# A change to a kernel

A Trainium2 kernel in raw Bass. Each change is traced through the code before it is run; then its result is given, and at the end why.

## The inputs

From the reference program:

~~~python
D_MODEL = 1024
BATCH = 1
SEQ = 512
DEPTH = 2
DEC_BATCH = 8
DEC_SEQ = 4
PAST_LEN = 1024
PAGE_SIZE = 128
HEAD_DIM = 64
N_HEADS_A = 8
N_KV_A = 2
KV_REP = N_HEADS_A // N_KV_A
WINDOW = 128
ROT_DIM = HEAD_DIM // 4
ROPE_THETA = 500000.0
ATTN_SCALE = HEAD_DIM ** -0.5
NEG_INF = -1e30
N_HEADS_B = 4
DK_B = 128
DV_B = 128
HGRN_CHUNK = 64
N_B_LAYERS = (DEPTH + 1) // 2
CONV_W = 31
N_KEYS = 128
N_EXPERTS = N_KEYS * N_KEYS
PEER_HEADS = 8
PEER_TOPK = 16
PEER_DKH = 128
PEER_BLOCK = 256
NORM_EPS = 1e-6
QA = N_HEADS_A * HEAD_DIM
KVA = N_KV_A * HEAD_DIM
QB = N_HEADS_B * DK_B
VB = N_HEADS_B * DV_B
IN0_SPLITS = (QA, QA + KVA, QA + 2 * KVA, QA + 2 * KVA + QB, QA + 2 * KVA + 2 * QB, QA + 2 * KVA + 2 * QB + VB)
IN0_WIDTH = QA + 2 * KVA + 2 * QB + 2 * VB
MIX0_WIDTH = QA + VB
kernel_name = 'hybrid_swa_hgrn2_conformer_peer_step'
_drawn_inputs = setup_inputs
def setup_inputs(seed: int = 0) -> dict:
    key = jax.random.key(seed)
    ks = jax.random.split(key, 26)
    f32 = jnp.float32
    nrm = lambda k, shape, scale: jax.random.normal(k, shape, f32) * scale
    return {
        'x_prompt': nrm(ks[0], (BATCH, SEQ, D_MODEL), 1.0),
        'x_sample': nrm(ks[1], (DEC_BATCH, DEC_SEQ, D_MODEL), 1.0),
        'cache_swa_k': nrm(ks[2], (DEC_BATCH, WINDOW, N_KV_A, HEAD_DIM), 1.0),
        'cache_swa_v': nrm(ks[3], (DEC_BATCH, WINDOW, N_KV_A, HEAD_DIM), 1.0),
        'state_hgrn': nrm(ks[4], (DEC_BATCH, N_HEADS_B, DK_B, DV_B), 0.5),
        'state_conv': nrm(ks[5], (DEC_BATCH, CONV_W - 1, D_MODEL), 0.5),
        'norm_mix_g': 1.0 + nrm(ks[6], (DEPTH, D_MODEL), 0.05),
        'norm_ffn_g': 1.0 + nrm(ks[7], (DEPTH, D_MODEL), 0.05),
        'w_in0': nrm(ks[8], (D_MODEL, IN0_WIDTH), D_MODEL ** -0.5),
        'attn_q_norm_g': 1.0 + nrm(ks[9], (HEAD_DIM,), 0.05),
        'attn_k_norm_g': 1.0 + nrm(ks[10], (HEAD_DIM,), 0.05),
        'attn_sinks': nrm(ks[11], (N_HEADS_A,), 0.5),
        'hgrn_lb': nrm(ks[12], (N_B_LAYERS + 1, QB), 0.5),
        'hgrn_o_norm_g': 1.0 + nrm(ks[13], (DV_B,), 0.05),
        'w_out0': nrm(ks[14], (MIX0_WIDTH, D_MODEL), MIX0_WIDTH ** -0.5),
        'conv_w_pw1': nrm(ks[15], (D_MODEL, 2 * D_MODEL), D_MODEL ** -0.5),
        'conv_b_pw1': nrm(ks[16], (2 * D_MODEL,), 0.02),
        'conv_w_dw': nrm(ks[17], (CONV_W, D_MODEL), CONV_W ** -0.5),
        'conv_b_dw': nrm(ks[18], (D_MODEL,), 0.02),
        'conv_ln_g': 1.0 + nrm(ks[19], (D_MODEL,), 0.05),
        'conv_ln_b': nrm(ks[20], (D_MODEL,), 0.02),
        'conv_w_pw2': nrm(ks[21], (D_MODEL, D_MODEL), D_MODEL ** -0.5),
        'peer_w_q': nrm(ks[22], (DEPTH, D_MODEL, PEER_HEADS * 2 * PEER_DKH), D_MODEL ** -0.5),
        'peer_keys': nrm(ks[23], (DEPTH, PEER_HEADS, 2, N_KEYS, PEER_DKH), PEER_DKH ** -0.5),
        'peer_u': nrm(ks[24], (DEPTH, N_EXPERTS, D_MODEL), D_MODEL ** -0.5),
        'peer_v': nrm(ks[25], (DEPTH, N_EXPERTS, D_MODEL), PEER_HEADS ** -0.5),
    }
def setup_inputs(seed=0):
    import zlib
    import numpy as np
    out = dict(_drawn_inputs(seed))
    spreads = {}
    factors = {'attn_sinks': 4.58, 'conv_b_pw1': 2.703, 'conv_ln_b': 3.026}
    for name, (base, spread) in spreads.items():
        noise = np.random.default_rng([zlib.crc32(name.encode()), seed]).standard_normal(out[name].shape)
        drawn = base * np.exp(spread * noise) if base else spread * noise
        out[name] = __import__('jax').numpy.asarray(drawn.astype(out[name].dtype))
    for name, factor in factors.items():
        out[name] = (out[name] * factor).astype(out[name].dtype)
    return out
~~~

## The kernel

This version passes the check below. Parts that the changes do not touch are left out, as marked.

~~~python
from contextlib import ExitStack
import concourse.bass as bass
from concourse import mybir
F32 = mybir.dt.float32
F32R = mybir.dt.float32r
U32 = mybir.dt.uint32
ALU = mybir.AluOpType
ACT = mybir.ActivationFunctionType
X = mybir.AxisListType.X
P = 128
D = 1024
KC = D // P
NP, NS, SB, ST = 512, 32, 8, 4
# ... lines 14 to 18 left out
HD, WIN = 64, 128
HPEER, TOPK, NKEY = 8, 16, 128
NBLK = NP // P
CW = 31
SCALE = HD ** -0.5
CONV_DVE, CONV_PE = ((0, 1), (2, 3), (4, 5)), (6, 7)
NDIAG = 33
ND, NDB = 384, 3
DENSE, LONE = (0, 1, 2), (4, 3)
NPART = 15
# ... lines 29 to 33 left out
T_EXP = [46, 342]
N_EXP = 256
# ... lines 36 to 44 left out
AHEAD, FRONT = 48, 24
ASLOT = 3
def expert_order():
    out = [(0, e) for e in range(AHEAD)]
    kept = NKEY - AHEAD
    n = 0
    for p in range(kept):
        out.append((0, AHEAD + p))
        if (p + 1) * AHEAD // kept > n:
            out.append((1, n))
            n += 1
        if p >= 2:
            out.append((1, AHEAD + p - 2))
    out += [(1, e) for e in range(n, AHEAD)] + [(1, NKEY - 2), (1, NKEY - 1)]
    return out
EXPERT_ORDER = [(i, v, e) for i, (v, e) in enumerate(expert_order())]
POS_U = {e: i for i, v, e in EXPERT_ORDER if not v}
POS_V = {e: i for i, v, e in EXPERT_ORDER if v}
V_ORDER = [e for i, v, e in EXPERT_ORDER if v]
V_SEQ = {e: v for v, e in enumerate(V_ORDER)}
def tile_at(i):
    return EXPERT_ORDER[i] if 0 <= i < N_EXP else (i, None, None)
def ready_by(i):
    return min(N_EXP, i + (4 if i < AHEAD + 4 else 5))
TILES_AFTER = [0] * (ND // 8)
for _g in range(ND // 8):
    if _g < 32:
# ... lines 72 to 78 stand in the diff
def row_of(i):
    if i < ROWS4 + P:
        return (4, 0, i) if i < ROWS4 else (3, 0, i - ROWS4)
    i -= ROWS4 + P
    return (4, 1, i) if i < ROWS4 else (3, 1, i - ROWS4)
def rows_by(step):
    return max(0, step - AHEAD + 1) * N_ROWS // (N_EXP - AHEAD)
def raw_buffer(t):
    for t0 in T_EXP:
        if t0 <= t < t0 + N_EXP:
            return (t - t0) % 4
    return t % 2
def ring_slot(t):
    for t0 in T_EXP:
        if t0 <= t < t0 + AHEAD:
            return (t - t0) % AHEAD_SLOTS
        if t0 <= t < t0 + N_EXP:
            return (t - t0) % SLOTS
    return t % SLOTS
RAW_BEFORE, RAW_COUNT, SLOT_BEFORE = [], [], []
_last, _n, _held = [None] * 4, [0] * 4, [None] * SLOTS
for _t in range(N_TILES):
    _b, _s = raw_buffer(_t), ring_slot(_t)
# ... lines 102 to 122 left out
CC = {"ident": (0, 128), "ones": (128, 128), "iota": (256, 128), "quad": (384, NS)}
# ... lines 124 to 128 left out
def build(nc, xT, stream, utab, vtab, params, consts, mconsts, reset, keysT, kcacheT, vcache, kvcache_n, state_h, convT,
          yT, kwin_p, vwin_p, hs_p, cb_p, kwin_s, vwin_s, hs_s, cb_s):
    ctx = ExitStack()
    with ctx:
        def sb(name, shape, dt=F32, where=ctx):
            return where.enter_context(nc.sbuf_tensor(name, shape, dt))
        def sem(name):
            return ctx.enter_context(nc.semaphore(name))
# ... lines 137 to 149 left out
        ident, ones, iota = cc("ident"), cc("ones"), cc("iota")
# ... lines 151 to 204 left out
        with ExitStack() as z:
            with ExitStack() as zz:
                hf_peer = sb("hf_peer", [P, KC, NT], F32, zz)
            with ExitStack() as zz:
                oh2 = sb("oh2", [P, 2, 8, P], F32, zz)
                oh1 = sb("oh1", [P, 2, 8, P], F32, zz)
            sb("ohpad", [P, KC * NT], F32, z)
            with ExitStack() as zz:
                keys = sb("keys", [P, 16, P], F32, zz)
                qh = sb("qh", [P, 2, NT], F32, zz)
                sc2 = sb("sc2", [P, 4, P], F32, zz)
            with ExitStack() as zz:
                ga = sb("ga", [P, ASLOT, ND], F32, zz)
                pick = sb("pick", [P, 3, 16, NCAND], F32, zz)
            sb("keypad", [P, 16 * P + 2 * NT + 5 * P], F32, z)
            sv = sb("sv", [P, NTILE, 16, 16], F32, z)
            si = sb("si", [P, NTILE, 16, 16], U32, z)
            sif = sb("sif", [P, 16, 16], F32, z)
            cand = sb("cand", [P, 8, NCAND], F32, z)
            cand2 = sb("cand2", [P, 8, NCAND], F32, z)
            cidx = sb("cidx", [P, 8, NCAND], F32, z)
            fv = sb("fv", [P, 8, 16], F32, z)
            fi = sb("fi", [P, 8, 16], U32, z)
            pos = sb("pos", [P, 8, 16], F32, z)
            eidx = sb("eidx", [P, 8, 16], F32, z)
# ... lines 230 to 236 stand in the diff
            gt = sb("gt", [P, GSLOT, ND], F32, z)
            sb("gapad", [P, KC * NT + ASLOT * ND - 2 * WSLOT * ND - GSLOT * ND], F32, z)
            with ExitStack() as zz:
                rows = sb("rows", [P, ROW_SLOTS, D], F32, zz)
            with ExitStack() as zz:
                ysb = sb("ysb", [P, NDB, D], F32, zz)
            sb("rowpad", [P, ROW_SLOTS * D], F32, z)
            gv = sb("gv", [P, ASLOT, ND], F32, z)
            acc = {b: sb(f"acc{b}", [P, D], F32, z) for b in LONE}
            av = {b: sb(f"av{b}", [P, P], F32, z) for b in LONE}
            wv = {b: sb(f"wv{b}", [P, P], F32, z) for b in LONE}
            at_lone = 14700
            sb("lonepad", [P, at_lone - KC * NT - ROW_SLOTS * D - 2 * ASLOT * ND - 2048 - 4 * P], F32, z)
            htok = {b: sb(f"htok{b}", [P, D], F32, z) for b in LONE}
            gidx = {b: sb(f"gidx{b}", [P, P if b == 3 else ROWS4], U32, z) for b in LONE}
            glone = {b: sb(f"glone{b}", [P, P if b == 3 else ROWS4], F32, z) for b in LONE}
            raw_more = [sb(f"raw{i}", [P, D], F32, z) for i in range(2, 4)]
# ... lines 254 to 264 left out
        PA, PB = psum[0:2], psum[2:4]
# ... lines 266 to 270 left out
        gdram = nc.dram_tensor("gate_matrix", [2, ND // 64, P, NKEY, 64], F32, kind="Internal").ap()
        adram = nc.dram_tensor("units_ahead", [2, AHEAD, P, ND], F32, kind="Internal").ap()
        s_gm = sem("gate_tokens_done")
# ... lines 274 to 290 left out
        s_lo = sem("lo_ready")
# ... lines 292 to 305 left out
        A = nc.scalar
# ... lines 307 to 310 left out
            def done(self, ins):
                self.n += 1
                ins.then_inc(self.s, 1)
            def sync(self):
                self.eng.wait_ge(self.s, self.n)
# ... lines 316 to 320 left out
        def _(sp):
            sp.dma_start(xt[:], xT.rearrange("(k p) n -> p k n", p=P)).then_inc(s_x, 16)
            def load(t):
                b = raw_buffer(t)
                if RAW_BEFORE[t] is not None:
                    sp.wait_ge(s_lo, RAW_BEFORE[t] + 1)
                sp.dma_start(raw[b][:], stream[t if t < T_EXP[0] else t - 128]).then_inc(s_raw[b], 16)
            def load_expert(l, i):
                t = T_EXP[l] + i
                b = raw_buffer(t)
                _, is_v, e = EXPERT_ORDER[i]
                if RAW_BEFORE[t] is not None:
                    sp.wait_ge(s_lo, RAW_BEFORE[t] + 1)
# ... lines 334 to 337 left out
            def write_gates(l, h):
                sp.wait_ge(s_gs, (ND // 8) * l + 8 * h + 8)
# ... lines 340 to 345 left out
            def load_gate(l, v):
# ... lines 347 to 351 left out
                if e < AHEAD:
                    if e >= ASLOT:
                        sp.wait_ge(s_wl, NKEY * l + V_SEQ[e - ASLOT] + 1)
                    sp.wait_ge(s_asp[e % ASLOT], 16 * ((AHEAD // ASLOT) * l + e // ASLOT + 1))
                    sp.dma_start(gv[:, e % ASLOT, :], adram[l, e]).then_inc(s_ald[e % ASLOT], 16)
            def experts(l):
                for i in range(7):
                    load_expert(l, i)
                for i in range(N_EXP):
                    if i == AHEAD - 2:
                        sp.wait_ge(s_gm, (ND // 8) * (l + 1))
                        for b in range(2):
                            sp.wait_ge(s_gw[b], 16 * (ND // 64) * (l + 1))
                    if i >= AHEAD - 2 and tile_at(i + 4)[1]:
                        load_gate(l, V_SEQ[tile_at(i + 4)[2]])
                    if 1 <= i <= AHEAD:
                        write_units(l, i - 1)
                    if i + 7 < N_EXP:
                        load_expert(l, i + 7)
                    for h in range(ND // 64):
                        if i == TILES_BEFORE[8 * h + 7] - 1:
                            write_gates(l, h)
            for t in range(T_EXP[0]):
                load(t)
            experts(0)
            for t in range(T_PW1, T_EXP[1]):
# ... lines 378 to 414 left out
        s_at = sem("tile_scores_done")
        s_am = sem("tile_scores_masked")
        s_oc = sem("chunk_out_done")
        s_oce = sem("tile_out_evacuated")
        s_kv = sem("chunk_kv_done")
        s_S = sem("state_updated")
        s_sl = [sem(f"sample_state_loaded{i}") for i in range(4)]
        s_so = [sem(f"sample_state_stored{i}") for i in range(4)]
        s_hsp = sem("prompt_state_stored")
        s_hsq = sem("head_squares_ready")
        s_hs = sem("head_sum_done")
        s_hr = sem("head_root_ready")
        s_mixf = sem("mixer_out_ready")
        s_sc = sem("key_scores_done")
        s_scf = sem("key_scores_read")
        s_gx = sem("gate_shifted")
        s_ge = sem("gate_exp_ready")
# ... lines 432 to 439 stand in the diff
        s_row = [sem(f"row{i}_loaded") for i in range(ROW_SLOTS)]
        s_rd = sem("row_consumed")
        s_ag = sem("lone_gelu_ready")
        s_wv = sem("lone_weights_ready")
        s_wh = sem("gated_hi_ready")
        s_yev = sem("expert_out_read")
        s_ydv = sem("expert_out_read_by_dve")
        s_yt = sem("expert_out_transposed")
        s_ya = sem("expert_out_added")
        s_sg = sem("glu_sigmoid_ready")
        s_u = sem("glu_ready")
        s_dg = sem("tap_diagonal_ready")
        s_dgu = sem("tap_diagonal_used")
        s_cvp = [sem(f"conv_done{k}") for k in range(KC)]
        s_ms = sem("mean_sum_done")
        s_cen = sem("centered")
        s_csq = sem("centered_squares_ready")
# ... lines 457 to 478 left out
        def _(pe):
# ... lines 480 to 489 left out
            def proj(t, first=False, event=None):
                pe.wait_ge(s_lo, t + 1)
                for k in range(KC):
                    if first:
                        pe.wait_ge(s_hl, 8 * H_EVENT[event] + k + 1)
                    for i, (w, h) in enumerate(((ring_hi, hh), (ring_hi, hl), (ring_lo, hh))):
                        for a in range(2):
                            m = T.matmul(PA[t % 2][:, a, 0:HALF], w[:, ring_slot(t), k * P:(k + 1) * P],
# ... lines 498 to 669 left out
            def choice(l, n):
# ... lines 671 to 673 left out
                else:
                    pe.wait_ge(s_slT, NDB * l + n)
# ... lines 676 to 679 left out
            def gate_group(l, g):
                e = (ND // 8) * l + g
                pe.wait_ge(s_oh, e + 1)
                pe.wait_ge(s_oha, e + 1)
# ... lines 684 to 687 left out
                for i in range(8):
                    m = T.matmul(PA[e % 2][:, i // 4, (i % 4) * P:(i % 4 + 1) * P],
                                 oh2[:, e % 2, i, :], oh1[:, e % 2, i, :], start=True, stop=True)
                m.then_inc(s_gm, 1)
            def experts(l):
                t0, b_e = T_EXP[l], NKEY * l
                def units(e):
                    t = t0 + POS_U[e]
                    pe.wait_ge(s_lo, t + 1)
# ... lines 697 to 700 left out
                    for k in range(KC):
                        for i, (w, h) in enumerate(((ring_hi, hh), (ring_hi, hl), (ring_lo, hh))):
                            m = T.matmul(PB[1][:, (e + 1) % 2, 0:ND], w[:, ring_slot(t), k * P:(k + 1) * P],
                                         h[:, k, 0:ND], start=(k == 0 and i == 0), stop=(k == KC - 1 and i == 2))
                    m.then_inc(s_used, 1)
                def values(e):
                    t, v_n = t0 + POS_V[e], V_SEQ[e]
                    pe.wait_ge(s_lo, t + 1)
                    pe.wait_ge(s_wl, b_e + v_n + 1)
                    for c in range(NDB):
                        for i, (w, v) in enumerate(((wh, ring_hi), (wh, ring_lo), (wl, ring_hi))):
                            for a in range(2):
                                m = T.matmul(psum[c][:, a, :], w[:, v_n % WSLOT, c * P:(c + 1) * P],
                                             v[:, ring_slot(t), 512 * a:512 * a + 512],
                                             start=(v_n == 0 and i == 0), stop=(v_n == NKEY - 1 and i == 2))
                    m.then_inc(s_used, 1)
                for i in range(FRONT - 1):
                    units(i)
                choice(l, 0)
                units(FRONT - 1)
                i = FRONT
                for g in range(ND // 8):
                    gate_group(l, g)
                    for m in range(TILES_AFTER[g]):
# ... lines 725 to 728 left out
                for i in range(i, AHEAD):
                    units(i)
                pe.wait_ge(s_gs, (ND // 8) * (l + 1))
                pe.wait_ge(s_slT, NDB * (l + 1))
                for i, is_v, e in EXPERT_ORDER[AHEAD:]:
# ... lines 734 to 745 left out
                for k in range(KC):
# ... lines 747 to 749 left out
                    for c in range(NDB):
# ... lines 751 to 840 left out
        def _(act):
            ch = Chain(act, s_a)
            def hi(t):
                b = raw_buffer(t)
# ... lines 845 to 847 left out
                A.activation(ring_hi[:, ring_slot(t), :], raw[b][:], ACT.Copy).then_inc(s_hi, 1)
            def norm(n):
# ... lines 850 to 855 left out
                A.activation(tok2(root[:, :]), both(SUMS[n]), ACT.Sqrt, bias=eps, scale=1.0 / D)\
                    .then_inc(s_root, 1)
                for k in range(KC):
                    act.wait_ge(s_hf, 8 * n + k + 1)
                    A.activation(hh[:, k, :], HF[n][:, k, :], ACT.Copy).then_inc(s_hh, 1)
            def evac(t, out, fn=ACT.Copy):
                act.wait_ge(s_used, t + 1)
                A.activation(tok2(out), both(PA[t % 2]), fn).then_inc(s_ev, 1)
            def attn_exp(u):
                b = u % 2
                act.wait_ge(s_nm, u + 1)
                for g in range(2):
                    ch.done(A.activation(sm[b][:, g, :], sm[b][:, g, :], ACT.Exp, bias=st8[:, b, 2 + g:3 + g],
                                         accum_out=st8[:, b, 6 + g:7 + g]))
                A.activation(st8[:, b, 8:10], st8[:, b, 4:6], ACT.Exp).then_inc(s_pe, 1)
            def attn_pT(u):
                act.wait_ge(s_t, u + 1)
                if u >= 2:
                    act.wait_ge(s_o, u - 1)
                A.activation(pT[u % 2], PB[1][:, 0, :].rearrange("p (a q) -> p a q", a=4), ACT.Copy)\
                    .then_inc(s_pt, 1)
            def attn_out(u):
                blk, j = divmod(u, 4)
# ... lines 879 to 884 stand in the diff
                    t = T_WQ[l] + i
                    if i >= 2:
                        act.wait_ge(s_sc, N_WQ * l + i - 1)
                    if t + LOOK < T_WQ[l] + N_WQ:
                        hi(t + LOOK)
                    evac(t, qh[:, i % 2, :])
                for i, b in enumerate((3, 4)):
                    act.wait_ge(s_ht, 2 * l + i + 1)
                    A.activation(htok[b].rearrange("p (a n) -> p a n", a=2), PA[i][:, :, :], ACT.Copy)\
                        .then_inc(s_hx, 1)
                for i in range(3):
                    hi(T_EXP[l] + i)
            def select_exp(l, i):
                H = HEADS[(LONE + DENSE)[i]]
                act.wait_ge(s_gx, NTILE * l + i + 1)
                A.activation(sel[:, 2, 0:H, :], r16[:, 0:H, :], ACT.Exp).then_inc(s_ge, 1)
            def experts(l):
                t0, b_e = T_EXP[l], NKEY * l
                def gelu(e):
                    act.wait_ge(s_used, t0 + POS_U[e] + 1)
                    n = e // ASLOT
                    if e >= AHEAD + ASLOT:
                        act.wait_ge(s_wl, b_e + V_SEQ[e - ASLOT] + 1)
                    elif e >= ASLOT or l:
                        act.wait_ge(s_asp[e % ASLOT], 16 * ((AHEAD // ASLOT) * l + n))
                    A.activation(ga[:, e % ASLOT, :], PB[1][:, (e + 1) % 2, 0:ND], ACT.Gelu).then_inc(s_ga, 1)
                def gated_hi(v):
                    e = V_ORDER[v]
                    act.wait_ge(s_w, b_e + v + 1)
                    if v >= WSLOT:
                        act.wait_ge(s_used, t0 + POS_V[V_ORDER[v - WSLOT]] + 1)
                    src = gv if e < AHEAD else ga
                    A.activation(wh[:, v % WSLOT, :], src[:, e % ASLOT, :], ACT.Copy).then_inc(s_wh, 1)
                def tile_step(i):
                    for j in range(ready_by(i - 1) if i else 3, ready_by(i)):
                        if j >= AHEAD + AHEAD_SLOTS and j < AHEAD + SLOTS:
                            for b in range(2):
                                act.wait_ge(s_gw[b], 16 * (ND // 64) * (l + 1))
                        hi(t0 + j)
                    if i in EXP_BEFORE:
                        select_exp(l, EXP_BEFORE[i])
                    if i and not tile_at(i - 1)[1]:
                        gelu(tile_at(i - 1)[2])
                    if i >= AHEAD - 2 and tile_at(i + 2)[1]:
                        gated_hi(V_SEQ[tile_at(i + 2)[2]])
                def stage_group(n, q):
                    e = (ND // 8) * l + n * 16 + q
                    act.wait_ge(s_gm, e + 1)
                    if q % 8 == 0:
                        h = 2 * n + q // 8
                        for b in range(2):
                            if h:
                                act.wait_ge(s_gw[b], 16 * ((ND // 64) * l + h))
                            m = A.activation(stage[:, 64 * b:64 * b + 64, 0:8].rearrange("p k t -> p t k"),
                                             PA[e % 2][:, :, :].rearrange("p a (t k) -> p (a t) k", t=4)
                                             [:, :, 64 * b:64 * b + 64], ACT.Copy)
                        m.then_inc(s_gs, 1)
                    else:
                        c = 8 * (q % 8)
                        A.activation(stage[:, :, c:c + 8].rearrange("p k t -> p t k"),
                                     PA[e % 2][:, :, :].rearrange("p a (t k) -> p (a t) k", t=4), ACT.Copy)\
                            .then_inc(s_gs, 1)
                for i in range(FRONT):
# ... lines 948 to 956 stand in the diff
                        for m in range(TILES_AFTER[16 * n + q]):
                            tile_step(TILES_BEFORE[16 * n + q] + m)
                for i in range(TILES_BEFORE[-1], N_EXP):
                    tile_step(i)
                    for b, at in ((4, 80), (3, 156)):
                        if i == at:
                            w = P if b == 3 else ROWS4
                            act.wait_ge(s_rd, N_ROWS * l + (ROWS4 if b == 4 else ROWS4 + P))
                            A.activation(av[b][:, 0:w], av[b][:, 0:w], ACT.Gelu).then_inc(s_ag, 1)
                act.wait_ge(s_used, t0 + N_EXP)
                act.wait_ge(s_rd, N_ROWS * (l + 1))
                for c in (0, 2):
                    A.activation(ysb[:, c, :].rearrange("p (a n) -> p a n", a=2), psum[c][:, :, :], ACT.Copy)\
                        .then_inc(s_yev, 1)
            act.dma_start(par[:], params).then_inc(s_par, 16)
            act.dma_start(con[:], consts).then_inc(s_par, 16)
            act.dma_start(mc[:], mconsts).then_inc(s_mc, 16)
# ... lines 974 to 980 left out
            for m in range(N_IN):
                if m + LOOK < N_IN:
                    hi(m + LOOK)
                if m < 5:
# ... lines 985 to 987 left out
                    ch.done(A.activation(tok2(zq[:, m, :]), both(PA[m % 2]), ACT.Copy))
# ... lines 989 to 997 left out
                if 1 <= m <= 5:
# ... lines 999 to 1001 left out
                    A.activation(tok2(rt), both(PB[0]), ACT.Sqrt, bias=eps, scale=1.0 / HD).then_inc(s_qroot, 1)
                if m == 7:
                    act.wait_ge(s_vt, 1)
                    A.activation(vtok[:, 1:5, :], PB[0][:, 0, :].rearrange("p (b f) -> p b f", b=4), ACT.Copy)\
                        .then_inc(s_vev, 1)
                    ch.done(A.activation(kvo[:, 0, :], PB[0][:, 1, 0:P], ACT.Copy))
                    A.activation(kvo[0:NS, 1:3, :],
                                 PB[0][0:NS, 1, P:3 * P].rearrange("p (i f) -> p i f", i=2), ACT.Copy)\
# ... lines 1010 to 1027 left out
            A.activation(hK[:, :, :], gates[:, 0:4, :], ACT.Sigmoid, scale=-1.0).then_inc(s_ha, 1)
# ... lines 1029 to 1031 left out
            A.activation(vnew[:, :, :], PA[0][0:ST, :, :].rearrange("p a (b f) -> p (a b) f", b=4), ACT.Copy)\
                .then_inc(s_dv, 1)
            act.wait_ge(s_dnm, 1)
            for c in range(2):
                ch.done(A.activation(pd[:, c, :], pd[:, c, :], ACT.Exp, bias=st8[:, 0, 2 + c:3 + c],
# ... lines 1037 to 1039 left out
            ch.done(A.activation(pdT[:, :, :], PB[1][:, 0, 0:2 * P].rearrange("p (c q) -> p c q", c=2), ACT.Copy))
            ch.sync()
            act.wait_ge(s_dv, 1)
            A.activation(pdN[:, :, :], PB[1][0:ST, 0, 2 * P:4 * P].rearrange("p (c q) -> p c q", c=2), ACT.Copy)\
                .then_inc(s_dpt, 1)
            act.wait_ge(s_do, 1)
            for g in range(2):
                r = slice(64 * g, 64 * g + 64)
                o = PB[1][r, 1, 0:256].rearrange("p (b g r t) -> p g r b t", b=8, g=2, r=4)[:, g]
                A.activation(zq[r, 0:4, NP:NT].rearrange("p r (b t) -> p r b t", b=8), o, ACT.Copy)\
# ... lines 1050 to 1055 left out
            A.activation(hT2[:, :, :], hT1[:, :, :], ACT.Exp, scale=-1.0).then_inc(s_ha, 1)
# ... lines 1057 to 1066 left out
            A.activation(small[:, 1:2], small[:, 0:1], ACT.Copy).then_inc(s_ha, 1)
            act.wait_ge(s_dend, 2)
            for h in range(4):
                A.activation(hh[:, h, :], zq[:, h, :], ACT.Copy).then_inc(s_hh, 1)
            def tile_out(b):
                R = ROWS[b]
                act.wait_ge(s_oc, CPT * (b + 1))
                A.activation(hO[:, :, b * P:b * P + R],
                             PB[0][:, b % 2, :].rearrange("p (h t) -> p h t", h=4)[:, :, 0:R], ACT.Copy)\
# ... lines 1076 to 1081 left out
            def head_root(i, h):
                a, b = HPART[i]
                act.wait_ge(s_hs, 4 * i + h + 1)
                A.activation(hQ1[:, h, a:b], PA[1][:, h % 2, 0:b - a], ACT.Sqrt, bias=eps, scale=1.0 / P)\
                    .then_inc(s_hr, 1)
            for s in range(NCH):
                b, c = divmod(s, CPT)
                R = ROWS[b]
                if c == 0:
# ... lines 1091 to 1093 left out
                    A.activation(vt[b % 2][0:R, :, :],
                                 PA[b % 2][0:R, 1, :].rearrange("p (h f) -> p h f", h=4), ACT.Copy)\
# ... lines 1096 to 1098 left out
                A.activation(km[s % 2][0:R, :, :], PA[b % 2][0:R, 0, :].rearrange("p (h f) -> p h f", h=4),
                             ACT.Copy, scale=mcc("rows" if b < NBLK else "rows_s")[0:R, c:c + 1])\
# ... lines 1101 to 1113 left out
            for h in range(4):
                act.wait_ge(s_mixf, 4 + h + 1)
                A.activation(hh[:, 4 + h, :], hO[:, h, :], ACT.Copy).then_inc(s_hh, 1)
# ... lines 1117 to 1129 left out
            for i in range(16):
                if T_PW1 + LOOK + i < T_PW2 + KC:
                    hi(T_PW1 + LOOK + i)
                if i % 2:
# ... lines 1134 to 1137 left out
                    A.activation(tok2(sg[:, m % 2, :]), both(PA[(T_PW1 + i) % 2]), ACT.Sigmoid,
                                 bias=pc("b1", 8 + m)).then_inc(s_sg, 1)
                if i == 7 or i == 15:
                    for d in (range(0, NDIAG) if i == 7 else range(NDIAG, CW * len(CONV_PE))):
                        if d >= NDIAG:
                            act.wait_ge(s_dgu, d - NDIAG + 1)
                        A.activation(diag[:, d % NDIAG, :], ident, ACT.Copy,
                                     scale=pc("wdw", CW * CONV_PE[d // CW] + d % CW)).then_inc(s_dg, 1)
            for n, k in enumerate(CONV_PE):
                act.wait_ge(s_dgu, CW * (n + 1))
                ch.done(A.activation(cv[:, k, 0:NP], PCV[n][:, 0, 0:NP], ACT.Identity, bias=pc("bdw", k)))
                A.activation(cv[:, k, NP:NT], PCV[n][:, 1, 0:NS], ACT.Identity, bias=pc("bdw", k))\
# ... lines 1150 to 1158 left out
            A.activation(tok2(root[:, :]), both(PB[1]), ACT.Sqrt, bias=eps, scale=1.0 / D).then_inc(s_cr, 1)
            for k in range(KC):
                act.wait_ge(s_ln, k + 1)
                A.activation(cv[:, k, :], cv[:, k, :], ACT.Silu, bias=pc("lnb", k)).then_inc(s_si, 1)
            for k in range(KC):
                act.wait_ge(s_si, k + 1)
                A.activation(hh[:, k, :], cv[:, k, :], ACT.Copy).then_inc(s_hh, 1)
# ... lines 1166 to 1176 left out
        def _(dve):
# ... lines 1178 to 1246 left out
            def select(l, i, part):
# ... lines 1248 to 1253 left out
                if part == 0:
# ... lines 1255 to 1268 left out
                elif part == 1:
                    for h in range(H):
                        ch.done(V.max(fv[:, h, 0:8], cand[:, h, :]))
                elif part == 2:
# ... lines 1273 to 1276 left out
                elif part == 3:
                    for h in range(H):
                        ch.done(V.max(fv[:, h, 8:16], cand2[:, h, :]))
                elif part == 4:
                    if done >= 1:
                        dve.wait_ge(s_ge, done)
                    if i >= 3:
                        dve.wait_ge(s_selT, NDB * l + i - 2)
                    elif i == 0 and l:
                        dve.wait_ge(s_selT, NDB * l)
# ... lines 1287 to 1290 left out
                elif part == 5:
                    ch.done(V.tensor_copy(pos[:, 0:H, :], fi[:, 0:H, :]))
                elif part in (6, 9, 12):
                    h0 = part - 6
                    w = min(3, H - h0)
                    if w > 0:
                        ch.done(V.tensor_tensor(
# ... lines 1298 to 1300 left out
                            iota[:, 0:NCAND].unsqueeze(1).to_broadcast([P, 16 * w, NCAND]), ALU.is_equal))
                elif part in (7, 10, 13):
                    h0 = part - 7
# ... lines 1304 to 1308 left out
                else:
                    h0 = part - 8
# ... lines 1311 to 1313 left out
                if part == NPART - 1:
# ... lines 1315 to 1322 left out
                                                0.5 / NKEY - 0.5, ALU.mult, ALU.add))
                        ch.step(V.tensor_scalar(sel[:, 0, :, :], sel[:, 0, :, :], 12582912.0, -12582912.0,
                                                ALU.add, ALU.add))
                        ch.done(V.scalar_tensor_tensor(out=sel[:, 1, :, :], in0=sel[:, 0, :, :],
                                                       scalar=-float(NKEY), in1=eidx[:, :, :],
                                                       op0=ALU.mult, op1=ALU.add))
                    else:
                        V.tensor_scalar(gidx[n][:, :].rearrange("p (h r) -> p h r", h=H), eidx[:, 0:H, :],
                                        float(l * NKEY * P), None, ALU.add).then_inc(s_gi, 1)
                    ch.sync()
                    V.memset(small[:, 5:6], 0.0).then_inc(s_sel, 1)
            def onehots(l, n, q):
                e = (ND // 8) * l + n * 16 + q
                if q == 0:
                    dve.wait_ge(s_slT, NDB * l + n + 1)
                    if n == 0:
                        dve.wait_ge(s_ht, 2 * (l + 1))
                if n * 16 + q >= 2:
# ... lines 1341 to 1354 stand in the diff
                def low(t):
                    dve.wait_ge(s_hi, t + 1)
                    V.tensor_tensor(ring_lo[:, ring_slot(t), :], raw[raw_buffer(t)][:],
                                    ring_hi[:, ring_slot(t), :].bitcast(F32), ALU.subtract).then_inc(s_lo, 1)
                def gate(v):
                    e = V_ORDER[v]
                    src = gv if e < AHEAD else ga
                    if e < AHEAD:
                        dve.wait_ge(s_ald[e % ASLOT], 16 * ((AHEAD // ASLOT) * l + e // ASLOT + 1))
                    else:
                        dve.wait_ge(s_ga, b_e + e + 1)
                    dve.wait_ge(s_gld[v % GSLOT], 16 * ((NKEY // GSLOT) * l + v // GSLOT + 1))
                    V.tensor_tensor(src[:, e % ASLOT, :], src[:, e % ASLOT, :], gt[:, v % GSLOT, :], ALU.mult)\
                        .then_inc(s_w, 1)
                def gated_lo(v):
                    e = V_ORDER[v]
                    src = gv if e < AHEAD else ga
# ... lines 1372 to 1374 left out
                def row(i):
                    b, is_v, j = row_of(i)
                    slot = (N_ROWS * l + i) % ROW_SLOTS
                    n = (N_ROWS * l + i) // ROW_SLOTS + 1
                    if is_v and j == 0:
                        w = P if b == 3 else ROWS4
                        dve.wait_ge(s_ag, 2 * l + (1 if b == 4 else 2))
                        V.tensor_tensor(wv[b][:, 0:w], av[b][:, 0:w], glone[b][:, :], ALU.mult).then_inc(s_wv, 1)
                        dve.wait_ge(s_wv, 2 * l + (1 if b == 4 else 2))
                    dve.wait_ge(s_row[slot], 16 * n)
                    if not is_v:
                        V.tensor_tensor_reduce(out=rows[:, slot, :], in0=rows[:, slot, :], in1=htok[b][:, :], scale=1.0,
                                               scalar=0.0, op0=ALU.mult, op1=ALU.add,
                                               accum_out=av[b][:, j:j + 1]).then_inc(s_rd, 1)
                    elif j == 0:
                        V.tensor_scalar(acc[b][:, :], rows[:, slot, :], wv[b][:, 0:1], None, ALU.mult)\
                            .then_inc(s_rd, 1)
                    else:
# ... lines 1393 to 1411 stand in the diff
                        row(n_row)
                        n_row += 1
                    if i >= AHEAD - 3 and tile_at(i + 3)[1]:
                        gate(V_SEQ[tile_at(i + 3)[2]])
                dve.wait_ge(s_used, t0 + N_EXP)
                dve.wait_ge(s_rd, N_ROWS * (l + 1))
                V.tensor_copy(ysb[:, 1, :].rearrange("p (a n) -> p a n", a=2), psum[1][:, :, :]).then_inc(s_ydv, 1)
                dve.wait_ge(s_yt, (KC + 1) * l + 1)
                V.tensor_tensor(xt[:, :, NP:NT], xt[:, :, NP:NT],
                                PB[1][:, 0, 0:NS * KC].rearrange("p (k t) -> p k t", k=KC), ALU.add).then_inc(s_ya, 1)
                for k in range(KC):
                    dve.wait_ge(s_yt, (KC + 1) * l + k + 2)
                    V.tensor_tensor(xt[:, k, 0:NP], xt[:, k, 0:NP], y_bank(k), ALU.add).then_inc(s_ya, 1)
            V.memset(small[:], 0.0).then_inc(s_v, 1)
            ch.n += 1
            ch.sync()
            V.memset(small[:, 0:1], EPS).then_inc(s_eps, 1)
# ... lines 1429 to 1504 left out
            def views(a, i=None):
                out = []
                for h in range(4):
                    for lo, hi_, C in ((0, NP, 16), (NP, NT, ST)):
                        v = a[:, h, lo:hi_].rearrange("p (c t) -> p c t", t=C)
                        if i is not None:
                            m = (C // 2 - 1) if i == "mid" else C - 1
                            v = v[:, :, m:m + 1].to_broadcast([P, (hi_ - lo) // C, C])
# ... lines 1513 to 1584 left out
            def residual(t0, base):
                for i in range(KC):
                    dve.wait_ge(s_used, t0 + i + 1)
                    V.tensor_tensor(tok2(xt[:, i, :]), tok2(xt[:, i, :]), both(PA[(t0 + i) % 2]), ALU.add)\
# ... lines 1589 to 1639 left out
            dve.wait_ge(s_cr, 1)
            ch.step(V.reciprocal(root[:, :], root[:, :]))
            for k in range(KC):
                V.scalar_tensor_tensor(out=cv[:, k, :], in0=cv[:, k, :], scalar=pc("lng", k), in1=root[:, :],
                                       op0=ALU.mult, op1=ALU.mult).then_inc(s_ln, 1)
            for k in range(KC):
                dve.wait_ge(s_si, k + 1)
            lo_parts([cv[:, k, :] for k in range(KC)], "ln")
            residual(T_PW2, 8)
            retrieval(1)
            experts(1)
        @block.gpsimd
        def _(pool):
            def lo(t, slot, buf):
                pool.wait_ge(s_hi, t + 1)
                nc.gpsimd.tensor_tensor(ring_lo[:, slot, :], raw[buf][:], ring_hi[:, slot, :].bitcast(F32),
                                        ALU.subtract).then_inc(s_lo, 1)
# ... lines 1657 to 1671 stand in the diff
                    b, is_v, j = row_of(i)
                    if i == 0:
                        pool.wait_ge(s_gi, 2 * (l + 1))
                        pool.wait_ge(s_gm, (ND // 8) * (l + 1))
                        pool.wait_ge(s_gs, (ND // 8) * (l + 1))
                    if i >= ROW_SLOTS:
                        pool.wait_ge(s_rd, g - ROW_SLOTS + 1)
                    nc.gpsimd.indirect_dma_start(
                        out=rows[:, g % ROW_SLOTS, :], out_offset=None, in_=vtab if is_v else utab,
                        in_offset=bass.IndirectOffsetOnAxis(ap=gidx[b][:, j:j + 1], axis=0))\
                        .then_inc(s_row[g % ROW_SLOTS], 16)
            lo_run(0, N_IN)
            pool.wait_ge(s_used, N_IN)
            pool.dma_start(kcat[:, :, 0:WIN], kcacheT).then_inc(s_dload, 16)
            pool.dma_start(vcat[:, :, :], vcache).then_inc(s_dload, 16)
            pool.wait_ge(s_qr, 5)
            pool.dma_start(resm, reset).then_inc(s_reset, 16)
            pool.wait_ge(s_o, 16)
            def load_state(b):
                pool.dma_start(Ssm[b % 4], state_h[b].rearrange("h k v -> k h v")).then_inc(s_sl[b % 4], 16)
            for b in range(4):
                load_state(b)
            for b in range(SB):
                pool.wait_ge(s_S, 2 + NPC + b)
                pool.dma_start(hs_s[b].rearrange("h k v -> k h v"), Ssm[b % 4]).then_inc(s_so[b % 4], 16)
                if 1 <= b <= SB - 4:
                    pool.wait_ge(s_so[(b - 1) % 4], 16)
                    load_state(b + 3)
            pool.dma_start(hs_p.rearrange("h k v -> k h v"), Sb[NPC % 2]).then_inc(s_hsp, 16)
            for i in range(4):
                pool.wait_ge(s_so[i], 16 * (SB // 4))
            pool.wait_ge(s_hsp, 16)
            lo_run(T_OUT, T_OUT + N_OUT)
# ... lines 1705 to 1711 stand in the diff
            pool.wait_ge(s_used, T_EXP[0] + N_EXP)
            for k in range(KC):
                pool.dma_start(us[:, k, :, 0:CW - 1], convT[k * P:(k + 1) * P]).then_inc(s_conv, 16)
            lo_run(T_PW1, T_PW2)
            lo_run(T_PW2, T_PW2 + KC)
            pool.wait_ge(s_res, 9)
# ... lines 1718 to 1724 stand in the diff
def kernel(**inputs):
    import numpy as np
    import concourse.bacc as _bacc
    from concourse import mybir as _mybir
    from concourse.bass_utils import run_bass_kernel_spmd as _run
    i = {k: np.asarray(v) for k, v in inputs.items()}
    f32 = np.float32
    def chan(v, w=1):
        return v.reshape(-1, P).T
    def tiles(w):
        return w.reshape(KC, P, -1, P).transpose(2, 1, 0, 3).reshape(-1, P, D)
    order = [h for j in range(4) for h in (j, 4 + j)]
    w_in = i["w_in0"]
    q = w_in[:, 0:512].reshape(D, 8, HD)[:, order].reshape(D, 512)
    k, v = w_in[:, 512:640], w_in[:, 640:768]
    qb, fb, ib, gb = (w_in[:, 768 + 512 * n:768 + 512 * (n + 1)] for n in range(4))
    w_out = i["w_out0"]
    wo = np.concatenate([w_out[0:512].reshape(8, HD, D)[order].reshape(512, D), w_out[512:]], 0)
    pw1 = i["conv_w_pw1"].reshape(D, 2, KC, P).transpose(0, 2, 1, 3).reshape(D, 2 * D)
    parts = [tiles(x) for x in (q, k, v, fb, qb, gb, ib, wo, i["peer_w_q"][0])]
    def unit_tiles(l):
        return i["peer_u"][l].reshape(NKEY, P, KC, P).transpose(0, 3, 2, 1).reshape(NKEY, P, D)
    parts.append(unit_tiles(0))
    parts += [tiles(pw1), tiles(i["conv_w_pw2"]), tiles(i["peer_w_q"][1])]
    parts.append(unit_tiles(1))
    stream = np.concatenate(parts, 0)
# ... lines 1751 to 1779 left out
    dist = qi + WIN - ki
    ok = (dist >= 0) & (dist < WIN)
    mcn[:, 256:512] = np.where(ok, 0.0, -1e30)
    mcn[:, 512:768] = np.where(ok & (ki >= WIN), 0.0, -1e30)
    dist = (WIN + r[:, None] % ST) - np.arange(WIN + ST)[None, :]
    mcn[:, 768:900] = np.where((dist >= 0) & (dist < WIN), 0.0, -1e30)
# ... lines 1786 to 1825 left out
~~~

## The check

Each version is built for the chip and then run in the instruction-level simulator with its race detector on. The run must end, and the outputs must be finite and agree with the reference within bounds. A version can fail by a data race, a semaphore race, a deadlock, NaN or inf, wrong values, a read of memory that it has not written, or a refusal by the build. The simulator fills memory that was never written with NaN and refuses most reads of bytes that still belong to an earlier tile. The race detector takes semaphore waits and drains, with what follows from them, as order. Queue order serves between TensorE's matmuls and transposes, except in the row-tile case below; on another engine it does not order a compute instruction's write after an earlier compute instruction's read, whatever the distance. It also counts as data races, when nothing orders them, two engines on one PSUM bank and 32-partition quadrant, reads included; two matmuls from different row tiles of one tiling mode into one bank and quadrant; and two Pool instructions in which different Q7 cores both read or both write the same 16 partitions, the cores being counted from each operand's start partition. A wait on an engine's compute instruction covers its earlier compute instructions. Most reads of SBUF or PSUM bytes last written under another tensor's name are refused, padding included.

## Change 1, to the kernel above

~~~diff
--- before.py
+++ after.py
@@ -72,7 +72,10 @@
         TILES_AFTER[_g] = {1: 1, 3: 1, 5: 1, 7: 2}.get(_g % 8, 0)
 TILES_AFTER[39] = 2
 TILES_BEFORE = [FRONT + sum(TILES_AFTER[:_g]) for _g in range(ND // 8)]
-EXP_BEFORE = {3: 0, 8: 1, 19: 2}
+SEL_QUANTA = [(0, (0,)), (0, (1, 2, 3, 4, 5)), (0, (6, 7, 8, 9, 10, 11, 12, 13, 14))] + [
+    (i, parts) for i in (1, 2) for parts in ((0,), (1, 2), (3, 4, 5), (6, 7), (8,), (9, 10), (11,), (12, 13), (14,))]
+EXP_BEFORE = {2: 0, 6: 1, 15: 2}
+ACT_OH = 3
 ROW_SLOTS = 5
 ROWS4 = 32
 N_ROWS = 2 * (ROWS4 + P)
@@ -230,7 +233,8 @@
             r16 = sb("r16", [P, 8, 16], F32, z)
             r8 = sb("r8", [P, 2, 8], F32, z)
             sel = sb("sel", [P, 3, 8, 16], F32, z)
-            slT = sb("slT", [P, 2, 3, P], F32, z)
+            slT = sb("slT", [P, 2, 4, P], F32, z)
+            dist = sb("dist", [P, ACT_OH, P], F32, z)
         with ExitStack() as z:
             wh = sb("wh", [P, WSLOT, ND], F32R, z)
             wl = sb("wl", [P, WSLOT, ND], F32R, z)
@@ -432,8 +436,8 @@
         s_sel = sem("selection_ready")
         s_selT = sem("selection_transposed")
         s_slT = sem("selection_T_ready")
-        s_oh = sem("key1_onehots_ready")
-        s_oha = sem("key2_onehots_ready")
+        s_oh = sem("dve_onehots_ready")
+        s_oha = sem("act_onehots_ready")
         s_ht = sem("lone_tokens_transposed")
         s_hx = sem("lone_tokens_ready")
         s_gi = sem("row_numbers_ready")
@@ -879,6 +883,22 @@
                 act.wait_ge(s_o, u + 1)
                 A.activation(zq[:, j, blk * P:(blk + 1) * P], PB[1][:, 1, 0:P], ACT.Copy)\
                     .then_inc(s_oe, 1)
+            def onehots(l, n, q):
+                e = (ND // 8) * l + n * 16 + q
+                if n * 16 + q >= 2:
+                    act.wait_ge(s_gm, e - 1)
+                if e:
+                    act.wait_ge(s_oha, e)
+                for j in range(ACT_OH):
+                    c = 8 * q + j
+                    ch.done(A.activation(dist[:, j, :], iota, ACT.Abs, scale=-1.0,
+                                         bias=slT[:, n % 2, 0, c:c + 1]))
+                ch.sync()
+                for j in range(ACT_OH):
+                    c = 8 * q + j
+                    m = A.activation(oh1[:, e % 2, j, :], dist[:, j, :], ACT.Relu,
+                                     scale=slT[:, n % 2, 3, c:c + 1], bias=slT[:, n % 2, 2, c:c + 1])
+                m.then_inc(s_oha, 1)
             def retrieval(l):
                 norm(1 if l == 0 else 3)
                 for i in range(N_WQ):
@@ -948,9 +968,16 @@
                     tile_step(i)
                 for n in DENSE:
                     act.wait_ge(s_selT, NDB * l + n + 1)
-                    A.activation(slT[:, n % 2, :, :], PB[0][:, 0, 0:3 * P].rearrange("p (i r) -> p i r", i=3),
-                                 ACT.Copy).then_inc(s_slT, 1)
+                    ch.done(A.activation(slT[:, n % 2, 0:3, :], PB[0][:, 0, 0:3 * P].rearrange("p (i r) -> p i r", i=3),
+                                         ACT.Copy))
+                    ch.sync()
+                    A.activation(slT[:, n % 2, 3, :], PB[0][:, 0, 2 * P:3 * P], ACT.Copy, scale=-1.0)\
+                        .then_inc(s_slT, 1)
+                    act.wait_ge(s_slT, NDB * l + n + 1)
+                    onehots(l, n, 0)
                     for q in range(16):
+                        if q + 1 < 16:
+                            onehots(l, n, q + 1)
                         stage_group(n, q)
                         if q == 6 and n + 1 < NDB:
                             select_exp(l, 3 + n)
@@ -1341,14 +1368,11 @@
                     dve.wait_ge(s_gm, e - 1)
                 V.tensor_tensor(oh2[:, e % 2, :, :], iota.unsqueeze(1).to_broadcast([P, 8, P]),
                                 slT[:, n % 2, 1, 8 * q:8 * q + 8].unsqueeze(2).to_broadcast([P, 8, P]),
-                                ALU.is_equal).then_inc(s_oha, 1)
-                for j in range(8):
+                                ALU.is_equal)
+                for j in range(ACT_OH, 8):
                     c = 8 * q + j
                     m = V.tensor_scalar(oh1[:, e % 2, j, :], iota, slT[:, n % 2, 0, c:c + 1],
                                         slT[:, n % 2, 2, c:c + 1], ALU.is_equal, ALU.mult)
-                    if j < 7:
-                        ch.done(m)
-                ch.sync()
                 m.then_inc(s_oh, 1)
             def experts(l):
                 t0, b_e = T_EXP[l], NKEY * l
@@ -1393,19 +1417,28 @@
                         dve.wait_ge(s_rd, N_ROWS * l + i)
                         V.scalar_tensor_tensor(out=acc[b][:, :], in0=rows[:, slot, :], scalar=wv[b][:, j:j + 1],
                                                in1=acc[b][:, :], op0=ALU.mult, op1=ALU.add).then_inc(s_rd, 1)
-                for i in range(3):
-                    for part in range(NPART):
-                        select(l, i, part)
+                def tile_step(i):
+                    for j in range(ready_by(i - 1) if i else 3, ready_by(i)):
+                        low(t0 + j)
+                dve.wait_ge(s_lo, t0 + 3)
+                for i in range(FRONT):
+                    if i < len(SEL_QUANTA):
+                        s, parts = SEL_QUANTA[i]
+                        for part in parts:
+                            select(l, s, part)
+                    tile_step(i)
                 for n in DENSE:
                     for q in range(16):
+                        g = 16 * n + q
                         onehots(l, n, q)
                         if n + 1 < NDB and q >= 1:
                             select(l, 3 + n, q - 1)
-                dve.wait_ge(s_lo, t0 + AHEAD)
+                        if g:
+                            for m in range(TILES_AFTER[g - 1]):
+                                tile_step(TILES_BEFORE[g - 1] + m)
                 n_row = 0
-                for i in range(AHEAD - 3, N_EXP):
-                    for j in range(ready_by(i - 1), ready_by(i)):
-                        low(t0 + j)
+                for i in range(TILES_BEFORE[-1], N_EXP):
+                    tile_step(i)
                     if i >= AHEAD - 1 and tile_at(i + 1)[1]:
                         gated_lo(V_SEQ[tile_at(i + 1)[2]])
                     while n_row < rows_by(i):
@@ -1657,15 +1690,6 @@
             def lo_run(a, b):
                 for t in range(a, b):
                     lo(t, ring_slot(t), raw_buffer(t))
-            def ahead(l):
-                def tile_step(i):
-                    for j in range(ready_by(i - 1) if i else 3, min(AHEAD, ready_by(i))):
-                        lo(T_EXP[l] + j, ring_slot(T_EXP[l] + j), raw_buffer(T_EXP[l] + j))
-                for i in range(FRONT):
-                    tile_step(i)
-                for g in range(ND // 8):
-                    for m in range(TILES_AFTER[g]):
-                        tile_step(TILES_BEFORE[g] + m)
             def gather_rows(l):
                 for i in range(N_ROWS):
                     g = N_ROWS * l + i
@@ -1705,7 +1729,6 @@
             pool.wait_ge(s_res, 1)
             pool.dma_start(keys[:, :, :], keysT[0]).then_inc(s_keys, 16)
             lo_run(T_WQ[0], T_WQ[0] + N_WQ + 3)
-            ahead(0)
             gather_rows(0)
             pool.wait_ge(s_wl, NKEY)
             pool.wait_ge(s_yt, KC + 1)
@@ -1718,7 +1741,6 @@
             pool.wait_ge(s_out, 16 * 15)
             pool.dma_start(keys[:, :, :], keysT[1]).then_inc(s_keys, 16)
             lo_run(T_WQ[1], T_WQ[1] + N_WQ + 3)
-            ahead(1)
             gather_rows(1)
 _OUTS = [("yT", (D, NT)), ("kwin_p", (P, P)), ("vwin_p", (P, P)), ("s_p", (4, P, P)), ("cb_p", (D, CW - 1)),
          ("kwin_s", (SB, WIN, P)), ("vwin_s", (SB, WIN, P)), ("s_s", (SB, 4, P, P)), ("cb_s", (D, SB, CW - 1))]
~~~

### Trace

1. The diff, hunk by hunk.
 - Constants: adds `SEL_QUANTA` and `ACT_OH = 3`; `EXP_BEFORE` becomes `{2: 0, 6: 1, 15: 2}`.
 - SBUF: `slT` grows from [2,3,P] to [2,4,P]; `dist` [ACT_OH,P] is new.
 - Semaphores: `s_oh` and `s_oha` now mean the DVE and the ACT share.
 - ACT `onehots`: Abs into `dist`, Relu into `oh1[:, e % 2, 0:3]`, one `s_oha` per group.
 - ACT dense loop: two copies from PB[0] bank 0 to `slT`, one `s_slT`; `onehots` runs one group ahead of `stage_group`.
 - DVE `onehots`: `oh2` and `oh1` j = 3..7, one `s_oh`; the chain waits go.
 - DVE `experts`: selection in quanta, with `low` tiles interleaved from t0+3.
 - Pool: `ahead` and its two calls go.

2. Does the larger first scope reach the lone tensors? In words: `ohpad` 8·544 = 4352; `keypad` 2048+1088+640 = 3776, giving 8128; `sv` and `si` 1280 each (five tiles), 10688; `sif` 256, 10944. NCAND stands in an unprinted line; 50 is the count of pairs with (i+1)(j+1) ≤ 16, giving 1200 for the three candidate tensors, 12144. Four tensors of 128 bring 12656; `r16`, `r8`, `sel` add 528, 13184. New `slT` adds 1024, 14208; `dist` adds 384, 14592. `at_lone` is 14700, so `gidx`, written during selection, stays clear. `pick` must fit the pad beside `ga` (1152+48·NCAND ≤ 3776), so NCAND ≤ 54, and even 54 ends at 14688. The pool itself does not grow, since the second scope is longer.

3. Which second-scope tensors share the new bytes? `wh` to `gapad` end at 5504, `rows` at 10624, `gv` at 11776, `acc` at 13824, `av` at 14080, `wv` at 14336. So `wv` overlaps `dist`. DVE writes `av` and `wv` only behind `s_row`, whose gathers wait `s_gs` at 48(l+1). The last `s_gs` is an ACT instruction issued after the last Relu, and a wait on it covers earlier ACT work. In layer 1 the whole convolution chain lies between.

4. ACT one-hot arithmetic: dist = |−iota + idx|, exact for 0..127. Then relu(−g·dist + g) gives g at dist 0, exactly 0 at dist 1, and negative values clipped beyond. That needs g ≥ 0; `sel[:, 2]` holds the exponentials, so the gates are positive. Row 2 is the gate and row 0 is the key-1 index, as in DVE's `is_equal`/`mult`. The Trainium skill gives an ACTIVATE as func(scale·in + bias), with [P,1] pointers allowed for both.

5. ACT hazards on `dist`, `slT` and `oh1`. Group e waits `s_oha >= e`, so the previous Relus have finished before Abs overwrites `dist`; `ch.sync()` orders Relu after Abs. `slT` row 3 carries `s_slT`, which ACT itself waits before reading, and the wait covers the earlier copy to rows 0..2. For `oh1`, `s_gm >= e-1` means group e−2 has been read: e = 2 waits 1, e = 47 waits 46. At n = 2, `slT[0]` is rewritten after `stage_group(1,15)`, hence after `s_gm` 32; PE waited both one-hot semaphores, so all n = 0 readers are done.

6. Is `oh1` still clear of `hf_peer`, which has the same bytes? ACT waited `s_ht` twice in `retrieval`; DVE's reads of `hf_peer` precede `s_sel`, which leads through PE's `s_selT` to ACT. ACT's own copies went through `s_hh` to DVE. PE then reads j 0..2 from ACT and 3..7 from DVE under the name `oh1`, after both waits.

7. PSUM: both copies read PB[0] bank 0 after `s_selT`. The next `choice` waits `s_slT >= NDB*l+n`, set on the second read. That closes the bank.

8. Did removed chain waits on DVE leave something open? `oh2` and the five `oh1` writes go to disjoint bytes; the increment is on the last, and a wait on it covers the earlier ones. None reads another's output.

9. Tile counts. Groups 0..31 give 5 tiles per eight, 20 in all, and group 39 gives 2, so `TILES_BEFORE[-1]` = 24+22 = 46. DVE runs steps 0..23 in the front, 24..45 in the groups (after g, those of g−1; group 47 has none), then 46..255. `tile_step(0)` does j = 3, step 45 does j = 48, step 46 j = 49: no hole. Dropping loop index 45 drops `gate` only for position 48, which is unit 48 and not a value tile; `rows_by(45)` = 0.

10. `s_lo` now rises from DVE at t0+3. DVE waits `s_lo >= t0+3` first, which needs all of Pool's `lo_run`; Pool's next run waits `s_used` for the whole expert phase, and PE had waited `s_lo` there. No two setters overlap. Slot reuse is covered because `low` waits `s_hi`.

11. Deadlock in the front? DVE index 0: select 0 part 0, `low(t0+3)`. Index 1: parts 1..5, `low(t0+4)`. Index 2: parts 6..14 may wait `s_ge`; ACT's step 2 supplies it after hi(t0+5), whose load needs only lo(t0+1), from Pool. Select 1 has parts 3,4,5 at index 5; ACT serves it at step 6 after hi(t0+9), needing lo(t0+5), done at DVE step 2. Select 2 has those parts at 14, served at 15, and ends at index 20. PE's `choice(l,0)` follows unit 22, whose low part came at step 19. All 15 parts are listed for each selection, in order.

12. Deadlock in the groups? After one-hots g, DVE waits for hi's that ACT issues after staging g−1. ACT's one-hots g need only group g−2; staging g−1 needs group g−1, whose DVE share is issued. Middle case g = 16: tiles 28 and 29 have lower parts from earlier steps (j = i+3), so PE is not starved. SP: `write_gates(0)` at i = 26 first loads 33, needing lo(29) from step 26, which DVE runs after g = 6; ACT's stage 8 then proceeds. At i = 43 the load of 50 needs lo(46), step 43, run after g = 32, before stage 40. At i = 45 load 52 needs lo(48), run after g = 40. ACT's tile steps are unchanged, and it blocks no later stage on DVE's future work. `select_exp(3+n)` after stage 6 waits parts that DVE runs near q = 5 or 6, while one-hots 6 need only group 4.

13. Pool's `gather_rows` loses `ahead`, yet waits `s_gi`, `s_gm` and `s_gs` itself, so `rows` cannot land on live selection scratch.

14. No fault stands. The riskiest access is ACT's write of `dist` and `oh1` into shared bytes; `s_oha >= e` and `s_gm >= e-1` close it within a layer, and the gathers' `s_gs` wait closes the overlay of `dist` and `wv`. Residual risk lies in the unprinted selection waits and the exact NCAND. The forecast is a pass.

Verdict before the run: it passes the check (chance of passing: 86 in 100).

### Result

The version passed the check. It also gave the right result on a Trainium2 chip.

## Why change 1 passed

A near version read memory that it had not written, or went out of bounds:

~~~text
RuntimeError: Attempt to read data for sbuf tensor htok4 (id: 84) accessed memory that's potentially conflicting with
  - dist (line 137, 
~~~

From that version to this one:

~~~diff
--- before.py
+++ after.py
@@ -235,5 +235,5 @@
             sel = sb("sel", [P, 3, 8, 16], F32, z)
             slT = sb("slT", [P, 2, 4, P], F32, z)
-            dist = sb("dist", [P, 2, ACT_OH, P], F32, z)
+            dist = sb("dist", [P, ACT_OH, P], F32, z)
         with ExitStack() as z:
             wh = sb("wh", [P, WSLOT, ND], F32R, z)
@@ -888,12 +888,14 @@
                 if n * 16 + q >= 2:
                     act.wait_ge(s_gm, e - 1)
+                if e:
+                    act.wait_ge(s_oha, e)
                 for j in range(ACT_OH):
                     c = 8 * q + j
-                    ch.done(A.activation(dist[:, e % 2, j, :], iota, ACT.Abs, scale=-1.0,
+                    ch.done(A.activation(dist[:, j, :], iota, ACT.Abs, scale=-1.0,
                                          bias=slT[:, n % 2, 0, c:c + 1]))
                 ch.sync()
                 for j in range(ACT_OH):
                     c = 8 * q + j
-                    m = A.activation(oh1[:, e % 2, j, :], dist[:, e % 2, j, :], ACT.Relu,
+                    m = A.activation(oh1[:, e % 2, j, :], dist[:, j, :], ACT.Relu,
                                      scale=slT[:, n % 2, 3, c:c + 1], bias=slT[:, n % 2, 2, c:c + 1])
                 m.then_inc(s_oha, 1)
~~~

The tightest place is the overlay of the selection scratch on the second scope. `dist` is the last tensor of the first scope, while the second scope places `htok` behind `at_lone = 14700` elements. Summing the printed shapes, with NCAND taken as 50, `slT` ends at 14208. `dist = sb("dist", [P, ACT_OH, P], ...)` adds 384 and ends at 14592, short of `htok[4]`, the first of `LONE`.

The near version's `[P, 2, ACT_OH, P]` adds 768 and ends at 14976, which covers the first elements of `htok4`. ACT fills `htok[b]` in `retrieval`. The one-hots then write `dist`, and only afterwards does DVE read `htok[b]` in `row`. The message names exactly that pair, `htok4` and `dist`. The deciding rule is the check's: most reads of bytes last written under another tensor's name are refused.

Halving `dist` removes the second buffer, so the next group's Abs writes the bytes that the previous group's Relu reads. `if e: act.wait_ge(s_oha, e)` orders that, since `s_oha` rises on the group's last Relu and a wait covers the earlier ones. The single buffer without this wait was not run.

The trace in hindsight. Step 2 decided it: `dist` stops short of 14700, and even NCAND = 54 ends at 14688. It names `gidx`, while the message shows that `htok4` is the first tensor at risk.

Step 5 closes the single buffer's reuse correctly.

Step 12 is false in "Middle case g = 16: tiles 28 and 29". `TILES_BEFORE[15]` is 24 + 8 = 32, so the units just before group 16 are 32 and 33; their lower parts come from steps 29 and 30. The conclusion stands.

Steps 2 and 4 rested on left-out lines, for NCAND and for the gate normalisation behind "the gates are positive". The two runs bracket NCAND from 39 to 54 on these sums, and the pass settles the gate values for the check's inputs.

To carry over. When scratch is added or doubled in a scope whose bytes a later scope reuses, add up its end against the first later-scope tensor that is already live; where a buffer is halved to fit, look for the wait that orders its reuse.
